# A change to a kernel

A Trainium2 kernel in raw Bass. Each change is traced through the code before it is run; then its result is given, and at the end why.

## The inputs

From the reference program:

~~~python
D_MODEL = 2048
BATCH = 1
SEQ = 256
DEPTH = 1
MEM_LEN = 256
GRID_W = 64
N_MIXERS = 4
GROUP_W = D_MODEL // N_MIXERS
ML_HEADS = 4
ML_DH = GROUP_W // ML_HEADS
ML_CHUNK = 64
ML_CONV = 3
HG_HEADS = 4
HG_DK = GROUP_W // HG_HEADS
HG_CHUNK = 16
FN_GROUPS = 4
FN_CH = GROUP_W // FN_GROUPS
NA_HEADS = 8
NA_DH = GROUP_W // NA_HEADS
NA_KH = 8
NA_KW = 16
XA_HEADS = 4
XA_DH = D_MODEL // XA_HEADS
MOE_GROUPS = 4
MOE_PER_GROUP = 8
MOE_EXPERTS = MOE_GROUPS * MOE_PER_GROUP
MOE_TOPK = 2
MOE_FF = D_MODEL // 4
MOE_BLOCK = 128
EPS = 1e-6
F32 = jnp.float32
IN_SIZES = (GROUP_W, GROUP_W, GROUP_W, GROUP_W, 4 * ML_HEADS,
            GROUP_W, GROUP_W, GROUP_W, GROUP_W, GROUP_W,
            GROUP_W,
            GROUP_W, GROUP_W, GROUP_W)
IN_W = 13 * GROUP_W + 4 * ML_HEADS
kernel_name = 'hybrid_parallel_heads_hmoe_encoder'
_drawn_inputs = setup_inputs
def setup_inputs(seed: int = 0) -> dict:
    key = jax.random.key(seed)
    ks = jax.random.split(key, 24)
    nrm = lambda k, shape, scale: jax.random.normal(k, shape, F32) * scale
    gain = lambda k, shape: 1.0 + 0.02 * jax.random.normal(k, shape, F32)
    gate_base = jnp.tile(jnp.concatenate([jnp.zeros((ML_HEADS,), F32), jnp.linspace(3.0, 6.0, ML_HEADS, dtype=F32)]), 2)
    dsc = D_MODEL ** -0.5
    return {
        'x': nrm(ks[0], (BATCH, SEQ, D_MODEL), 1.0),
        'mem': nrm(ks[1], (BATCH, MEM_LEN, D_MODEL), 1.0),
        'norm_mix': gain(ks[2], (DEPTH, D_MODEL)),
        'norm_cross': gain(ks[3], (DEPTH, D_MODEL)),
        'norm_ffn': gain(ks[4], (DEPTH, D_MODEL)),
        'norm_final': gain(ks[5], (D_MODEL,)),
        'norm_mem': gain(ks[6], (D_MODEL,)),
        'w_in': nrm(ks[7], (DEPTH, D_MODEL, IN_W), dsc),
        'mlstm_conv': nrm(ks[8], (DEPTH, ML_CONV, 2 * GROUP_W), ML_CONV ** -0.5),
        'mlstm_gate_bias': gate_base[None, :] + nrm(ks[9], (DEPTH, 4 * ML_HEADS), 0.1),
        'hgrn_lower_bound': nrm(ks[10], (DEPTH, GROUP_W), 0.1),
        'na_rpb': nrm(ks[11], (DEPTH, NA_HEADS, 2 * NA_KH - 1, 2 * NA_KW - 1), 0.05),
        'group_gain': gain(ks[12], (DEPTH, D_MODEL)),
        'w_out': nrm(ks[13], (DEPTH, D_MODEL, D_MODEL), dsc),
        'xa_wq': nrm(ks[14], (DEPTH, D_MODEL, D_MODEL), dsc),
        'xa_wk': nrm(ks[15], (DEPTH, D_MODEL, D_MODEL), dsc),
        'xa_wv': nrm(ks[16], (DEPTH, D_MODEL, D_MODEL), dsc),
        'xa_wo': nrm(ks[17], (DEPTH, D_MODEL, D_MODEL), dsc),
        'moe_router_group': nrm(ks[18], (DEPTH, D_MODEL, MOE_GROUPS), dsc),
        'moe_router_expert': nrm(ks[19], (DEPTH, D_MODEL, MOE_EXPERTS), dsc),
        'moe_w1': nrm(ks[20], (DEPTH, MOE_EXPERTS, D_MODEL, MOE_FF), dsc),
        'moe_w3': nrm(ks[21], (DEPTH, MOE_EXPERTS, D_MODEL, MOE_FF), dsc),
        'moe_w2': nrm(ks[22], (DEPTH, MOE_EXPERTS, MOE_FF, D_MODEL), MOE_FF ** -0.5),
    }
def setup_inputs(seed=0):
    import zlib
    import numpy as np
    out = dict(_drawn_inputs(seed))
    spreads = {}
    factors = {'norm_cross': 8.0, 'norm_final': 7.543, 'norm_mem': 8.0, 'na_rpb': 2.695, 'norm_ffn': 8.0}
    for name, (base, spread) in spreads.items():
        noise = np.random.default_rng([zlib.crc32(name.encode()), seed]).standard_normal(out[name].shape)
        drawn = base * np.exp(spread * noise) if base else spread * noise
        out[name] = jnp.asarray(drawn.astype(out[name].dtype))
    for name, factor in factors.items():
        out[name] = (out[name] * factor).astype(out[name].dtype)
    return out
~~~

## The kernel

This version passes the check below. Parts that the changes do not touch are left out, as marked.

~~~python
from contextlib import ExitStack
import numpy as np
import concourse.bass as bass
from concourse import mybir
ALU = mybir.AluOpType
ACT = mybir.ActivationFunctionType
AX = mybir.AxisListType
F32 = mybir.dt.float32
I32 = mybir.dt.int32
U32 = mybir.dt.uint32
U8 = mybir.dt.uint8
F32R = mybir.dt.float32r
P = 128
D = 2048
KT = D // P
T = 256
NT = T // P
GW = 512
NH = 4
CH = 4
# ... lines 21 to 23 left out
NE = 32
NG = 4
PG = NE // NG
# ... lines 27 to 32 stand in the diff
EPS = 1e-6
GRID_W = 64
NA_H = 8
NA_D = 64
# ... lines 37 to 40 left out
XA_D = D // XA_H
NEG = -1.0e30
LOWEST = -3.0e38
W_IN = [
    ("mq", True, 0, 1.0), ("mk", True, 512, 1.0), ("mv", False, 1024, 1.0), ("mo", False, 1536, 1.0),
    ("hq", True, 2064, 1.0), ("hff", True, 2576, 1.0), ("hfb", True, 3088, 1.0), ("hi", False, 3600, 1.0),
    ("hg", False, 4112, 1.0), ("fu", True, 4624, 1.0), ("nq", True, 5136, NA_D ** -0.5), ("nk", True, 5648, 1.0),
# ... lines 48 to 50 left out
G_IN = len(W_IN)
# ... lines 52 to 80 left out
    before = (c[:, None] < c[None, :]) * 1.0
# ... lines 82 to 117 left out
def load_order():
    order = []
# ... lines 120 to 148 left out
def program(nc, ins, out, dbg=None):
    dbg = dbg or {}
    with ExitStack() as ctx:
# ... lines 152 to 156 left out
        arena = Arena(sb("arena", [P, 202 * 256]))
        extra = Arena(sb("extra", [P, 16 * 256]))
# ... lines 159 to 165 left out
        st = sb("stats", [P, 64])
        hmask = sb("hmask", [P, 2 * (HG_LEVELS - 1) * P], U8).rearrange("p (d l t) -> p d l t", d=2, t=P)
        ps = ctx.enter_context(nc.psum_tensor("ps", [P, 8, 512], F32))
# ... lines 169 to 229 left out
        down_ev, pick = arena(101.5, 512), arena(200, T)
        fgain, sq_out = arena(56, D), arena(152, 1024)
        hn = arena(64, NT, D)
        hg = arena(120, NT, D)
        DONE = ((0, 0), (1, 0), (0, 1), (1, 1))
        sel = arena(103.5, NT, EB)
        xe = [arena(48, KT, EB), arena(50, KT, EB)]
        sg, hT = arena(201.5, ECH, EB), arena(201, ECH, EB)
# ... lines 238 to 241 left out
        before, ones = routec[:, 0:P], routec[:, P:2 * P]
# ... lines 243 to 263 left out
        slot_kib = [kib + 8 * k for kib in (202, 104, 120, 152, 184, 80, 16, 32, 136, 168) for k in range(0, 2, UNIT)]
        order = load_order()
        unit_of = {unit: at for at, unit in enumerate(order)}
# ... lines 267 to 273 stand in the diff
            first = i - i % UNIT
            return unit_of[(n, m, first)] % len(slot_kib) if isinstance(n, int) and n < NE else last_units[(m, first)]
        def piece(n, m, i, many=1):
# ... lines 277 to 282 stand in the diff
            if len(shape) == 2:
                return vv.rearrange("p (a b) -> p a b", b=shape[1])
            if len(shape) == 3:
                return vv.rearrange("p (a b c) -> p a b c", b=shape[1], c=shape[2])
            return vv
        S = {}
        for n in ["xt_in0", "xt_in1", "x0_in", "x_in", "mem_in", "mem_t_in", "front_in", "cmix_in", "cdft_in", "cmask_in", "wg_in",
                  "bias_in0", "bias_in1", "wr_in", "fgain_in", "out_done",
# ... lines 291 to 295 left out
                  "hp_act", "hp_dve", "h_sub", "h_exp", "h_mulq", "h_mulk", "h_pe", "h_cp", "h_o", "h_oev",
                  "na_s", "na_m", "na_max", "na_p", "na_r", "na_t", "na_tev", "na_o", "na_y", "y_done",
                  "xs_pe", "xs_max", "xs_p", "xs_diag", "xs_t", "xs_tev", "xs_o", "xs_oa", "xs_od",
# ... lines 299 to 305 stand in the diff
        block = ctx.enter_context(nc.Block())
        w_src = {G_WK: "xa_wk", G_WV: "xa_wv", G_WO: "w_out", G_WQ: "xa_wq", G_XO: "xa_wo"}
        g1, g3, g2 = ins["moe_w1"][0], ins["moe_w3"][0], ins["moe_w2"][0]
        def split_chunk(g, i):
            return g * NCH + i, w_hi[0 if g < G_WO else 1]
        def dense_chunk(g, i):
            if g < G_IN:
                w, c0 = ins["w_in"][0], W_IN[g][2]
            else:
                base = G_IN + 4 * ((g - G_IN) // 4)
                w, c0 = ins[w_src[base]][0], 512 * (g - base)
            return w[i * CH * P:(i + 1) * CH * P, c0:c0 + 512].rearrange("(c p) n -> p c n", p=P)
        def of_expert(w, e):
            return w[e] if isinstance(e, int) else w[bass.ds(e, 1)].rearrange("a k n -> (a k) n")
        def expert_rows(e, m, i, many):
            if m < 2:
                return of_expert((g1, g3)[m], e).rearrange("(p k) n -> p k n", k=KT)[:, ECH * i:ECH * (i + many), :]
            rows_ = of_expert(g2, e).rearrange("(p c) d -> p c d", c=ECH)
            return rows_[:, i:i + many, :] if many > 1 else rows_[:, i, :]
        @block.sync
        def _(sp):
# ... lines 327 to 355 left out
            used = ("up_used0", "up_used1", "dn_used")
            def load_unit(at):
                n, m, i = order[at]
                parts, many = (2, 1) if at in IN_PARTS else (1, UNIT)
                for k in range(parts):
                    if at >= len(slot_kib):
                        was_n, was_m, was_i = order[at - len(slot_kib)]
# ... lines 363 to 369 stand in the diff
            load_dense(G_WO)
            sp.wait_ge(S["chunk_used"], G_WO * NCH)
            sp.dma_start(h, ins["x"][0].rearrange("(j p) d -> p j d", p=P)).then_inc(S["x_in"], 16)
# ... lines 373 to 382 left out
            for m in range(2):
                load_dense(G_XO + 2 + m)
                for at in (2 * m + 1, 2 * m + 2):
                    load_unit(at)
# ... lines 387 to 389 left out
            sp.wait_ge(S["chunk_used"], (G_XO + 4) * NCH)
            for at in range(7, len(order)):
# ... lines 392 to 402 stand in the diff
                for j in range(NT):
                    sp.wait_ge(S["fin_dve"], k * NT + (j + 1))
                    sp.wait_ge(S["fin_act"], k * NT + (j + 1))
                    sp.dma_start(out[0, j * P:(j + 1) * P, :], hg[:, j, :]).then_inc(S["out_done"], 16)
# ... lines 407 to 416 left out
        def _(pool):
# ... lines 418 to 420 left out
            for s in range(2 * HG_LEVELS):
# ... lines 422 to 424 left out
                pool.wait_ge(S["h_exp"], s + 1)
                if s >= 1:
# ... lines 427 to 444 stand in the diff
            def turn(n, src, part=range(KT // 2)):
                for kk in part:
# ... lines 447 to 573 left out
            last_in = lambda i: dense_split(G_IN - 1, W_IN[-1][1], split[G_IN], part=[i])
# ... lines 575 to 607 left out
            for s in range(2 * HG_LEVELS):
# ... lines 609 to 617 left out
                for hd in range(NH):
                    if lev < HG_LEVELS - 2:
                        for u in range(NT):
                            for half in range(2):
                                own = slice(half * 64, half * 64 + 64)
                                t_ = qk[:, hd, u * P + half * 64:u * P + half * 64 + 64]
                                last = mm(bank(b0 + u, NH, P)[own, hd, own], t_, t_, start=True, stop=True)
                    elif lev < HG_LEVELS - 1:
                        for u in range(NT):
                            t_ = qk[:, hd, u * P:(u + 1) * P]
# ... lines 628 to 807 left out
            def gather(n):
# ... lines 809 to 813 left out
                else:
                    pe.wait_ge(S["pick_all"], n - 1 if isinstance(n, int) else n)
# ... lines 816 to 819 left out
            def rank_rows(n):
                if not isinstance(n, int):
                    pe.wait_ge(S["xe_dve"], n + 1)
                elif n + 1 < NE:
                    pe.wait_ge(S["xe_dve"], n + 2)
                else:
                    pe.wait_ge(S["pick_all"], n)
                for j in range(NT):
                    of = rank1[:, n, j:j + 1] if isinstance(n, int) else over_rank[:, j:j + 1]
                    last = mm(ps[:, 5, j * P:(j + 1) * P], of.to_broadcast([P, P]), ident, start=True, stop=True)
                last.then_inc(S["row_pe"], 1)
            def arrived(n, m, i):
                if isinstance(n, int) and n < NE:
                    return 16 * landed[unit_of[(n, m, i - i % UNIT)]]
                return (n + (1 - NE + loads[slot_of(n, m, i)])) * 16
            def up(n, m, i, par):
# ... lines 836 to 840 left out
                pe.wait_ge(s_slot[slot_of(n, m, i)], arrived(n, m, i))
                for c in range(ECH):
                    last = mm(ps[EB * c:EB * (c + 1), m, :], xe[par][:, ECH * i + c, :], piece(n, m, i)[:, c, :],
                              start=(i == 0), stop=(i == ECH - 1))
                last.then_inc(S["up_used0" if m == 0 else "up_used1"], 1)
            def sums(n):
                if not (isinstance(n, int) and n == 0):
                    pe.wait_ge(S["e_h"], n)
                for m in range(2):
                    pe.wait_ge(S["ev_g" if m == 0 else "ev_u"], n + 1)
                    for c in range(ECH):
                        for own in HALVES:
                            last = mm(bank(2 + m, ECH, EB)[own, c, :], up_ev[:, m, c * P + own.start:c * P + own.stop], stack,
                                      start=True, stop=True)
                    last.then_inc(S["sum_g" if m == 0 else "sum_u"], 1)
            def down(n, i):
# ... lines 857 to 867 stand in the diff
                last.then_inc(S["dn_used"], 1)
            def comb(n, q, b0=6, behind=0, at=None):
# ... lines 870 to 877 stand in the diff
                    last = mm(ps[:, b0 + b, :], pick[rows_, j * P:(j + 1) * P], down_ev[rows_, :], start=True, stop=True)
                last.then_inc(S["c_pe"], 1)
            def products(n):
                sums(n)
                rank_rows(n)
                for i in range(ECH):
                    down(n, i)
            def block_n(n, back, par, then=True, counts=False):
                if counts:
                    pe.wait_ge(S["r_dve"], 4)
                    mm(ps[:, 7, 0:2 * OVB], ones, flat(ov_rhs), start=True, stop=True).then_inc(S["r_pe"], 1)
                if back is not None:
                    products(back)
                    if then:
                        gather(n + 1)
                for i in range(ECH):
                    up(n, 0, i, par)
                if back is None and then:
                    gather(n + 1)
                for i in range(ECH):
                    up(n, 1, i, par)
                    if back is not None:
                        comb(back, i)
            def finish_n(n):
                products(n)
                for q in range(4):
                    comb(n, q, 6 - 6 * (q % 2), 1, DONE[q])
            gather(0)
# ... lines 906 to 917 stand in the diff
        @block.scalar
        def _(act):
            fn = nc.scalar.activation
            steps, calls = [0], [0]
            def step(ins_):
                steps[0] += 1
                ins_.then_inc(S["act_step"], 1)
                act.wait_ge(S["act_step"], steps[0])
            def sqrt_table():
                fn(st[:, 60:61], ident[:, 0:1], ACT.Sqrt)
            def exp_table():
                fn(st[:, 60:61], ident[:, 0:1], ACT.Exp)
            def squares(src, to):
                sqrt_table()
                step(fn(to, src[:, 0, :], ACT.Square, accum_out=st[:, 0:1]))
                fn(to, src[:, 1, :], ACT.Square, accum_out=st[:, 1:2]).then_inc(S["sq_act"], 1)
            def rsqrt(w):
                calls[0] += 1
                act.wait_ge(S["var_dve"], calls[0])
                fn(st[:, 16:16 + w], st[:, 8:8 + w], ACT.Sqrt).then_inc(S["rs_act"], 1)
# ... lines 938 to 956 left out
            def high(g, part):
                for i in part:
# ... lines 959 to 962 left out
                    for u in range(2):
                        fn(hi_ring[(2 * n + u) % 4][:], ring_a[i][:, 2 * u:2 * u + 2, :], ACT.Copy).then_inc(S["w_hi"], 1)
            def dense_out(g, dst, scale=1.0):
# ... lines 966 to 968 left out
                fn(dst, ps[:, 2 * (g % 2), :] if len(dst.shape) == 2 else bank(2 * (g % 2), NH, P), ACT.Copy, scale=scale).then_inc(S["proj_a"], 1)
# ... lines 970 to 1020 left out
            def memory_hi(part):
                for n in part:
                    act.wait_ge(S["m_gain"], n + 1)
                    fn(split["mem"][0][:, CH * n:CH * (n + 1), :], mem_t[:, CH * n:CH * (n + 1), :], ACT.Copy).then_inc(S["m_hi"], 1)
            gates_f = [flat(buf[name]) for name in ("hff", "hfb")]
            for g in range(G_IN + 1):
# ... lines 1027 to 1030 left out
                if g == G_ML - 1:
                    act.wait_ge(S["gate_dve"], 3)
                    fn(gr[:, 2:4, :], gr[:, 2:4, :], ACT.Exp, scale=-1.0).then_inc(S["gate_act"], 1)
# ... lines 1034 to 1051 left out
                if g == G_IN - 1:
                    memory_hi((2, 3))
                    act.wait_ge(S["fn_pe"], 1)
                    fn(fa[:, 0].rearrange("p g c n -> p (g c n)"), flat(ps[:, 4:6, :]), ACT.Copy).then_inc(S["fn_act"], 1)
                    high(g, (2,))
                    act.wait_ge(S["yv_mo"], 1)
                    for j in range(NT):
                        fn(ysq[:, j, :], yml[:, j, :], ACT.Square, accum_out=st[:, j:j + 1]).then_inc(S["yv_sq"], 1)
                    for w in range(2):
                        fn(flat(htmp[w]), gates_f[w], ACT.Abs).then_inc(S["hp_act"], 1)
                    for w in range(2):
                        act.wait_ge(S["hp_act"], w + 1)
                        fn(flat(htmp[w]), flat(htmp[w]), ACT.Exp, scale=-1.0).then_inc(S["hp_act"], 1)
# ... lines 1065 to 1070 left out
                    fn(yfn[:, 0, :], ps[:, 6, :], ACT.Copy).then_inc(S["fn_act"], 1)
# ... lines 1072 to 1074 left out
                    for j in range(NT):
                        fn(ysq[:, j, :], yfn[:, j, :], ACT.Square, accum_out=st[:, 2 + j:3 + j]).then_inc(S["yv_sq"], 1)
# ... lines 1077 to 1085 left out
            fn(st[:, 24:28], st[:, 16:20], ACT.Exp, scale=-0.5).then_inc(S["yv_exp"], 1)
# ... lines 1087 to 1098 left out
            fn(y[:, 0, GW:2 * GW], ps[:, 4, :], ACT.Copy).then_inc(S["h_oev"], 1)
            for m in range(NA_H // 2 * NT):
# ... lines 1101 to 1106 left out
                for u in range(2):
                    fn(npr[:, u, :], ns[:, u, :], ACT.Exp, bias=st[:, 52 + u:53 + u], accum_out=st[:, 54 + u:55 + u]).then_inc(S["na_p"], 1)
# ... lines 1109 to 1113 left out
                fn(npt.rearrange("p u s t -> p (u s t)"), ps[:, 5, :], ACT.Copy).then_inc(S["na_tev"], 1)
# ... lines 1115 to 1145 left out
            def xa_exp(hd):
# ... lines 1147 to 1149 left out
                for j in range(NT):
                    fn(xp[hd][:, j, :], bank(4 + hd, NT, T)[:, j, :], ACT.Exp, bias=st[:, 52 + j:53 + j], scale=st[:, 62 + j:63 + j],
                       accum_out=st[:, 54 + j:55 + j]).then_inc(S["xs_p"], 1)
            def xa_turned(hd):
                act.wait_ge(S["xs_t"], hd + 1)
                fn(flat(xpt[hd]), ps[:, 4 + hd, :], ACT.Copy).then_inc(S["xs_tev"], 1)
            def xa_out_hi(hd):
                b0 = 2 - 2 * (hd % 2)
                act.wait_ge(S["xs_o"], hd + 1)
                fn(split[G_XO][0][:, 4 * hd:4 * hd + 4, :].rearrange("p c t -> p (c t)"), flat(ps[:, b0:b0 + 2, :]), ACT.Copy).then_inc(S["xs_oa"], 1)
# ... lines 1160 to 1179 left out
            def part_square(n, j):
                fn(arena(200, 512), h[:, j, GW * n:GW * (n + 1)], ACT.Square, accum_out=st[:, 44 + 4 * j + n:45 + 4 * j + n]).then_inc(S["sq_part"], 1)
# ... lines 1182 to 1201 left out
            def root_of(j):
                calls[0] += 1
                act.wait_ge(S["var_dve"], calls[0])
                fn(st[:, 16 + j:17 + j], st[:, 8 + j:9 + j], ACT.Sqrt).then_inc(S["rs_act"], 1)
            def normalised(j):
                act.wait_ge(S["rms_dve"], 2 + j)
                fn(hn[:, j, :], h[:, j, :], ACT.Copy, scale=st[:, 40 + j:41 + j]).then_inc(S["hn_act"], 1)
# ... lines 1209 to 1223 left out
            for j in range(NT):
                step(fn(gexp, logit[:, j, 0:NG], ACT.Exp, bias=negm[:, j:j + 1], scale=st[:, 40 + j:41 + j], accum_out=gsum[:, j:j + 1]))
            act.wait_ge(S["r_dve"], 3)
            fn(vdif, vdif, ACT.Exp).then_inc(S["r_act"], 1)
            def up_out(n, m):
                act.wait_ge(S["up_used0" if m == 0 else "up_used1"], n * ECH + ECH)
                if not (isinstance(n, int) and n == 0):
                    act.wait_ge(S["sum_g" if m == 0 else "sum_u"], n)
                fn(up_ev[:, m, :].rearrange("p (c q) -> p c q", c=ECH), ps[:, m, :].rearrange("p (q c) -> p c q", c=ECH), ACT.Copy).then_inc(S["ev_g" if m == 0 else "ev_u"], 1)
            def silu(n):
                act.wait_ge(S["sum_g"], n + 1)
# ... lines 1235 to 1277 stand in the diff
            first_block(0)
# ... lines 1279 to 1285 stand in the diff
                with act.If(b < nov):
                    act.wait_ge(S["out_done"], 16 * NT)
                    first_block(b + NE)
                    finish_n(b + NE, b + 1)
                    act.wait_ge(S["out_done"], b * (16 * NT) + 32 * NT)
                    fn(st[:, 60:61], ident[:, 0:1], ACT.Copy)
        @block.vector
        def _(dve):
            V = nc.vector
            steps, calls, norms = [0], [0], [0]
            def step(ins_):
                steps[0] += 1
                ins_.then_inc(S["dve_step"], 1)
                dve.wait_ge(S["dve_step"], steps[0])
            def rsqrt(w, inv):
                calls[0] += 1
                ss, var, root, r, t_ = st[:, 0:w], st[:, 8:8 + w], st[:, 16:16 + w], st[:, 24:24 + w], st[:, 32:32 + w]
                V.tensor_scalar(var, ss, inv, EPS, ALU.mult, ALU.add).then_inc(S["var_dve"], 1)
# ... lines 1304 to 1341 left out
            def dense_out(g, dst, scale=1.0):
                dve.wait_ge(S["chunk_used"], NCH * (g + 1))
                src = ps[:, 2 * (g % 2) + 1, :] if len(dst.shape) == 2 else bank(2 * (g % 2) + 1, NH, P)
                (V.tensor_copy(dst, src) if isinstance(scale, float) and scale == 1.0 else V.tensor_scalar(dst, src, scale, None, ALU.mult)).then_inc(S["proj_b"], 1)
            def dense_add(g, n):
                dve.wait_ge(S["chunk_used"], NCH * (g + 1))
                for j in range(NT):
                    hv = h[:, j, GW * n:GW * (n + 1)]
                    V.tensor_tensor(hv, ps[:, 2 * (g % 2) + j, :], hv, ALU.add).then_inc(S["proj_a" if j == 0 else "proj_b"], 1)
            def w_in_out(g, name, fm, _, scale):
# ... lines 1352 to 1357 left out
                V.scalar_tensor_tensor(buf[name], got, scale, bc_mid(x_rms, NH), ALU.mult, ALU.mult).then_inc(S["proj_b"], 1)
# ... lines 1359 to 1454 left out
            def memory_rows(part):
                for n in part:
                    at = mem_t[:, CH * n:CH * (n + 1), :]
                    V.tensor_tensor(at, at, bc_mid(mem_rms, CH), ALU.mult).then_inc(S["m_rows"], 1)
            def memory_gains(part):
                for n in part:
                    at = mem_t[:, CH * n:CH * (n + 1), :]
                    dve.wait_ge(S["m_rows"], n + 1)
                    V.tensor_tensor(at, at, bc_last(cols[:, 3 * KT + CH * n:3 * KT + CH * (n + 1)], T), ALU.mult).then_inc(S["m_gain"], 1)
# ... lines 1464 to 1469 left out
            for g in range(G_IN + 1):
# ... lines 1471 to 1504 left out
                if g == G_IN - 1:
# ... lines 1506 to 1517 left out
                    V.tensor_scalar(st[:, 8:12], st[:, 0:4], 1.0 / GW, EPS, ALU.mult, ALU.add).then_inc(S["yv_dve"], 1)
# ... lines 1519 to 1576 left out
            def first_norms():
                var, r, t_ = st[:, 8:12], st[:, 24:28], st[:, 32:36]
# ... lines 1579 to 1609 left out
            def newton(w):
                calls[0] += 1
                dve.wait_ge(S["rs_act"], calls[0])
                var, root, r, t_ = st[:, 8:8 + w], st[:, 16:16 + w], st[:, 24:24 + w], st[:, 32:32 + w]
# ... lines 1614 to 1617 left out
            def head_squares():
# ... lines 1619 to 1622 left out
                V.tensor_scalar(st[:, 8:8 + NT * NH], st[:, 0:NT * NH], 1.0 / P, EPS, ALU.mult, ALU.add).then_inc(S["var_dve"], 1)
# ... lines 1624 to 1630 left out
                step(V.tensor_tensor(yh, yh, buf["hg"], ALU.mult))
            def group_squares(m):
# ... lines 1633 to 1636 left out
                V.tensor_scalar(st[:, 8:8 + NT], st[:, 0:NT], 1.0 / GW, EPS, ALU.mult, ALU.add).then_inc(S["var_dve"], 1)
# ... lines 1638 to 1643 left out
            for m in range(NA_H // 2 * NT):
# ... lines 1645 to 1664 left out
                V.reciprocal(st[:, 44:46], st[:, 54:56]).then_inc(S["na_r"], 1)
# ... lines 1666 to 1668 left out
                for u in range(2):
                    c0 = 3 * GW + (2 * i + u) * NA_D
                    V.tensor_scalar(y[:, j, c0:c0 + NA_D], bank(6, 2, NA_D)[:, u, :], st[:, 44 + u:45 + u], None, ALU.mult).then_inc(S["na_y"], 1)
# ... lines 1672 to 1746 left out
            def last_add(j):
                hv = h[:, j, 3 * GW:4 * GW]
                V.tensor_tensor(hv, ps[:, 2 * ((G_XO + 3) % 2) + j, :], hv, ALU.add).then_inc(S["proj_a" if j == 0 else "proj_b"], 1)
# ... lines 1750 to 1756 left out
            def variance_of(j):
                dve.wait_ge(S["sq_part"], 7 + j)
                step(V.tensor_reduce(st[:, j:j + 1], st[:, 44 + 4 * j:48 + 4 * j], AX.X, ALU.add))
                V.tensor_scalar(st[:, 8 + j:9 + j], st[:, j:j + 1], 1.0 / D, EPS, ALU.mult, ALU.add).then_inc(S["var_dve"], 1)
            def inverse_of(j):
                calls[0] += 1
                var, root, r, t_ = (st[:, c + j:c + j + 1] for c in (8, 16, 24, 32))
# ... lines 1764 to 1767 left out
                V.scalar_tensor_tensor(st[:, 40 + j:41 + j], t_, 1.5, r, ALU.add, ALU.mult).then_inc(S["rms_dve"], 1)
# ... lines 1769 to 1807 left out
            def chosen(n, ranks):
                if not (isinstance(n, int) and n == 0):
                    dve.wait_ge(S["g_pe"], n)
                V.tensor_tensor(sel, bc_mid(iota1, NT), bc_last(ranks, EB), ALU.is_equal).then_inc(S["sel_dve"], 1)
            def ranks_of(n):
                return rank1[:, n, :] if isinstance(n, int) else rank1[:, bass.ds(n, 1), :].rearrange("p a j -> p (a j)")
            def weight_of(n, j):
                return weight[:, n, j:j + 1] if isinstance(n, int) else weight[:, bass.ds(n, 1), j]
            def tokens(n, par):
                dve.wait_ge(S["g_pe"], n + 1)
                if not isinstance(n, int):
                    dve.wait_ge(S["up_used1"], n * ECH - ECH)
                elif n >= 2:
                    dve.wait_ge(S["up_used1"], (n - 1) * ECH)
                V.transpose(xe[par], ps[:, 5, :].rearrange("p (q k) -> p k q", k=KT)).then_inc(S["xt_dve"], 1)
                dve.wait_ge(S["xt_dve"], n + 1)
                V.tensor_tensor(xe[par], xe[par], bc_last(ffn_gain, EB), ALU.mult).then_inc(S["xe_dve"], 1)
# ... lines 1825 to 1845 left out
            step(V.tensor_scalar(blocks, count, float(EB), None, ALU.is_gt))
            for k in range(2, OVK + 1):
                step(V.tensor_scalar(rtmp, count, float(k * EB), None, ALU.is_gt))
# ... lines 1849 to 1851 left out
            step(V.tensor_reduce(eid, rtmp, AX.X, ALU.add))
# ... lines 1853 to 1856 left out
            step(V.tensor_reduce(first, rtmp, AX.X, ALU.add))
            step(V.tensor_tensor(first, iotap, first, ALU.subtract))
            step(V.tensor_scalar(first, first, float(EB), float(EB), ALU.mult, ALU.add))
            for k, col_ in enumerate((eid, first)):
                last = V.tensor_scalar(ov_rhs[:, k, :], ident[:, 0:OVB], col_, None, ALU.mult)
            last.then_inc(S["r_dve"], 1)
# ... lines 1863 to 1880 stand in the diff
                picked(back)
                if then:
                    chosen(back + 2, ranks_of(back + 2))
                if then:
# ... lines 1885 to 1918 stand in the diff
            V.tensor_copy(table[0:1, 96:97], blk_in[0:1, NE - 1:NE])
            V.tensor_copy(over_first, ov[:, OVB:2 * OVB]).then_inc(S["tab_dve"], 1)
# ... lines 1921 to 1923 left out
            with dve.Fori(0, NE // 2 - 3) as e:
                block_n(e * 2 + 3, 1)
# ... lines 1926 to 1933 stand in the diff
                    n = b + NE
                    e = dve.value_load(table[0:1, bass.ds(b + 32, 1)], min_val=0, max_val=NE - 1)
# ... lines 1936 to 1939 left out
                    finish_n(n, e, b + 1)
# ... lines 1941 to 1962 left out
~~~

## The check

Each version is built for the chip and then run in the instruction-level simulator with its race detector on. The run must end, and the outputs must be finite and agree with the reference within bounds. A version can fail by a data race, a semaphore race, a deadlock, NaN or inf, wrong values, a read of memory that it has not written, or a refusal by the build. The simulator fills memory that was never written with NaN and refuses most reads of bytes that still belong to an earlier tile.

## Change 1, to the kernel above

~~~diff
--- before.py
+++ after.py
@@ -27,6 +27,7 @@
 ECH = 4
 UNIT = 2
 IN_PARTS = (10, 11)
+LAST = ((0, 512), (512, 512), (1024, 512), (1536, 256), (1792, 256))
 EB = 32
 OVK = -(-(T - EB) // EB)
 OVB = 2 * T // (EB + 1)
@@ -267,7 +268,7 @@
         loads = [0] * len(slot_kib)
         landed = []
         for at in range(len(order)):
-            loads[at % len(slot_kib)] += 2 if at in IN_PARTS else 1
+            loads[at % len(slot_kib)] += 2 if at in IN_PARTS else 0 if at >= len(order) - 2 else 1
             landed.append(loads[at % len(slot_kib)])
         last_units = {unit[1:]: unit_of[unit] % len(slot_kib) for unit in order if unit[0] == NE - 1}
         def slot_of(n, m, i):
@@ -277,6 +278,12 @@
             kib = slot_kib[slot_of(n, m, i)] + 8 * (i % UNIT)
             home, kib = (arena, kib) if kib < 202 else (extra, kib - 202)
             return home(kib, many * ECH, FF) if m < 2 else home(kib, many, D) if many > 1 else home(kib, D)
+        def last_weights(b):
+            w = LAST[b][1]
+            kib = slot_kib[(len(order) - 2 + (b > 1)) % len(slot_kib)] + (0, 8, 0, 8, 12)[b]
+            home, kib = (arena, kib) if kib < 202 else (extra, kib - 202)
+            return home(kib, ECH, w)
+        last_down = [down_ev, arena(156, 512)]
         def bank(b, *shape):
             w = int(np.prod(shape))
             vv = ps[:, b, 0:w]
@@ -299,7 +306,7 @@
                   "sq_part", "rms_dve", "hn_act", "sel_dve", "over_dve",
                   "xo_half", "r_pe", "r_dve", "r_act", "g_pe", "xt_dve", "row_pe", "tab_dve",
                   "xe_dve", "up_used0", "up_used1", "dn_used", "ev_g", "ev_u", "sum_g", "sum_u", "e_sg", "e_h",
-                  "ev_d", "pick_all", "c_pe", "c_add", "dn_last", "f_step", "f_sq", "f_var", "f_root", "f_inv", "f_gain", "fin_dve", "fin_act"]:
+                  "ev_d", "pick_all", "c_pe", "c_add", "last_in0", "last_in1", "last_in2", "last_in3", "last_in4", "last_dn", "last_d", "last_pe", "last_add", "last_sq", "f_step", "f_sq", "f_var", "f_root", "f_inv", "f_gain", "fin_dve", "fin_act"]:
             S[n] = sem(n)
         s_ring = [sem(f"ring_a{i}") for i in range(RING_A)]
         s_slot = [sem(f"slot{k}") for k in range(len(slot_kib))]
@@ -363,7 +370,8 @@
                         sp.wait_ge(S[used[was_m]], was_n * ECH + was_i + (k + 1 if parts == 2 else UNIT))
                     sp.dma_start(piece(n, m, i + k, many), expert_rows(n, m, i + k, many)).then_inc(s_slot[at % len(slot_kib)], 16)
             def load_over(e, n):
-                sp.wait_ge(S["dn_used"], n * ECH)
+                sp.wait_ge(S["dn_used"], n * ECH - ECH)
+                sp.wait_ge(S["last_dn"], len(LAST))
                 for m in range(3):
                     for i in range(0, ECH, UNIT):
                         sp.dma_start(piece(n, m, i, UNIT), expert_rows(e, m, i, UNIT)).then_inc(s_slot[slot_of(n, m, i)], 16)
@@ -392,11 +400,12 @@
                 if order[at] == (3, 0, 0):
                     sp.wait_ge(S["r_pe"], 1)
                     sp.dma_start(fgain, ins["norm_final"].rearrange("(a d) -> a d", a=1).to_broadcast([P, D])).then_inc(S["fgain_in"], 16)
-                if at == len(order) - 1:
+                if at >= len(order) - 2:
                     was_n, was_m, was_i = order[at - len(slot_kib)]
                     sp.wait_ge(S[used[was_m]], was_n * ECH + was_i + UNIT)
-                    sp.dma_start(piece(NE - 1, 2, 2), expert_rows(NE - 1, 2, 2, 1)).then_inc(S["dn_last"], 16)
-                    sp.dma_start(piece(NE - 1, 2, 3), expert_rows(NE - 1, 2, 3, 1)).then_inc(s_slot[at % len(slot_kib)], 16)
+                    for b in (0, 1) if at == len(order) - 2 else (2, 3, 4):
+                        c0, w = LAST[b]
+                        sp.dma_start(last_weights(b), of_expert(g2, NE - 1).rearrange("(p c) d -> p c d", c=ECH)[:, :, c0:c0 + w]).then_inc(S[f"last_in{b}"], 16)
                 else:
                     load_unit(at)
             def store(k):
@@ -427,18 +436,19 @@
                     pool.wait_ge(S["h_pe"], s)
                 nc.gpsimd.tensor_tensor(cut(hqk[s % 2]), cut(he[s % 2]), cut(buf["hff" if w == 0 else "hfb"]),
                                         ALU.mult).then_inc(S["h_mulk"], 1)
-            def gained(n):
-                for q in (0, 2):
-                    j = DONE[q][1]
-                    pool.wait_ge(S["c_add"], n * 4 + (q + 1))
-                    nc.gpsimd.tensor_tensor(hg[:, j, 0:1024], h[:, j, 0:1024], fgain[:, 0:1024], ALU.mult).then_inc(S["f_gain"], 1)
+            def gained(j):
+                nc.gpsimd.tensor_tensor(hg[:, j, 0:1024], h[:, j, 0:1024], fgain[:, 0:1024], ALU.mult).then_inc(S["f_gain"], 1)
             pool.wait_ge(S["fgain_in"], 16)
-            gained(NE - 1)
+            for j in range(NT):
+                pool.wait_ge(S["last_add"], NT + j + 1)
+                gained(j)
             pool.wait_ge(S["tab_dve"], 1)
             nov = pool.value_load(table[0:1, 96:97], min_val=0, max_val=OVB)
             with pool.Fori(0, OVB) as b:
                 with pool.If(b < nov):
-                    gained(b + NE)
+                    for q in (0, 2):
+                        pool.wait_ge(S["c_add"], b * 4 + (4 * (NE - 1) + q + 1))
+                        gained(DONE[q][1])
         @block.tensor
         def _(pe):
             mm = nc.tensor.matmul
@@ -857,11 +867,8 @@
                 if i == 0:
                     pe.wait_ge(S["e_h"], n + 1)
                     if not (isinstance(n, int) and n == 0):
-                        pe.wait_ge(S["ev_d"], n)
-                if isinstance(n, int) and n == NE - 1 and i == 2:
-                    pe.wait_ge(S["dn_last"], 16)
-                else:
-                    pe.wait_ge(s_slot[slot_of(n, 2, i)], arrived(n, 2, i))
+                        pe.wait_ge(S["ev_d"], n if isinstance(n, int) else n - 1)
+                pe.wait_ge(s_slot[slot_of(n, 2, i)], arrived(n, 2, i))
                 for b in range(4):
                     last = mm(ps[EB * b:EB * (b + 1), 4, :], hT[:, i, :], piece(n, 2, i)[:, b * 512:(b + 1) * 512],
                               start=(i == 0), stop=(i == ECH - 1))
@@ -870,8 +877,10 @@
                 u, j = (q // 2, q % 2) if at is None else at
                 if q == 0:
                     pe.wait_ge(S["pick_all"], n + 1)
-                    pe.wait_ge(S["ev_d"], n + 1)
-                if not (isinstance(n, int) and 4 * n + q <= behind):
+                    pe.wait_ge(S["ev_d"], n + 1 if isinstance(n, int) else n)
+                if not isinstance(n, int):
+                    pe.wait_ge(S["c_add"], n * 4 + (q - behind - 4))
+                elif 4 * n + q > behind:
                     pe.wait_ge(S["c_add"], n * 4 + (q - behind))
                 for b in range(2):
                     rows_ = slice(EB * (2 * u + b), EB * (2 * u + b + 1))
@@ -906,12 +915,44 @@
             block_n(0, None, 0)
             for n in range(1, NE):
                 block_n(n, n - 1, n % 2, then=(n < NE - 1), counts=(n == 1))
-            finish_n(NE - 1)
+            def last_products(b):
+                bank_, w = 4 + b % 2, LAST[b][1]
+                if b == 0:
+                    pe.wait_ge(S["e_h"], NE)
+                    pe.wait_ge(S["ev_d"], NE - 1)
+                elif b == 1:
+                    pe.wait_ge(S["pick_all"], NE)
+                else:
+                    pe.wait_ge(S["last_d"], b - 1)
+                pe.wait_ge(S[f"last_in{b}"], 16)
+                for i in range(ECH):
+                    last = mm(ps[EB * i:EB * (i + 1), bank_, 0:w], hT[:, i, :], last_weights(b)[:, i, :], start=True, stop=True)
+                last.then_inc(S["last_dn"], 1)
+            def last_comb(b, j):
+                w = LAST[b][1]
+                if j == 0:
+                    pe.wait_ge(S["last_d"], b + 1)
+                if b == 0:
+                    pe.wait_ge(S["pick_all"], NE)
+                    pe.wait_ge(S["c_add"], 4 * NE - 4)
+                elif b >= 2:
+                    pe.wait_ge(S["last_add"], NT * (b - 2) + j + 1)
+                mm(ps[:, 6 - 6 * (b % 2) + j, 0:w], pick[:, j * P:(j + 1) * P], last_down[b % 2][:, 0:w], start=True, stop=True).then_inc(S["last_pe"], 1)
+            sums(NE - 1)
+            rank_rows(NE - 1)
+            last_products(0)
+            for b in range(1, len(LAST)):
+                last_products(b)
+                for j in range(NT):
+                    last_comb(b - 1, j)
+            for j in range(NT):
+                last_comb(len(LAST) - 1, j)
             pe.wait_ge(S["tab_dve"], 1)
             nov = pe.value_load(table[0:1, 96:97], min_val=0, max_val=OVB)
             with pe.Fori(0, OVB) as b:
                 with pe.If(b < nov):
-                    pe.wait_ge(S["c_add"], b * 4 + 4 * NE)
+                    pe.wait_ge(S["c_add"], b * 4 + (4 * NE - 4))
+                    pe.wait_ge(S["last_add"], NT * len(LAST))
                     gather(b + NE)
                     block_n(b + NE, None, 0, then=False)
                     finish_n(b + NE)
@@ -1235,43 +1276,74 @@
                 if not (isinstance(n, int) and n == 0):
                     act.wait_ge(S["e_h"], n)
                 fn(flat(sg), flat(bank(2, ECH, EB)), ACT.Silu).then_inc(S["e_sg"], 1)
-            def down_out(n):
-                act.wait_ge(S["dn_used"], n * ECH + ECH)
-                if not (isinstance(n, int) and n == 0):
-                    act.wait_ge(S["c_pe"], n * 4)
+            def down_out():
                 fn(down_ev, ps[:, 4, :], ACT.Copy).then_inc(S["ev_d"], 1)
             def block_n(n, back):
                 if back is not None:
                     silu(back)
                 if back is not None:
-                    down_out(back)
+                    act.wait_ge(S["dn_used"], back * ECH + ECH)
+                    if not (isinstance(back, int) and back == 0):
+                        act.wait_ge(S["c_pe"], back * 4)
+                    down_out()
                 up_out(n, 0)
                 up_out(n, 1)
+            def root(j, k):
+                act.wait_ge(S["f_var"], k * NT + (j + 1))
+                fn(st[:, 16 + j:17 + j], st[:, 8 + j:9 + j], ACT.Sqrt).then_inc(S["f_root"], 1)
+            def scaled(j, k):
+                act.wait_ge(S["f_inv"], k * NT + (j + 1))
+                act.wait_ge(S["f_gain"], k * NT + (j + 1))
+                fn(hg[:, j, 0:1024], hg[:, j, 0:1024], ACT.Copy, scale=st[:, 24 + j:25 + j]).then_inc(S["fin_act"], 1)
+            def last_out(b):
+                w = LAST[b][1]
+                act.wait_ge(S["last_dn"], b + 1)
+                if b == 0:
+                    act.wait_ge(S["c_pe"], 4 * NE - 4)
+                elif b >= 2:
+                    act.wait_ge(S["last_pe"], NT * (b - 1))
+                fn(last_down[b % 2][:, 0:w], ps[:, 4 + b % 2, 0:w], ACT.Copy).then_inc(S["last_d"], 1)
+            def last_squares(b):
+                c0, w = LAST[b]
+                for j in range(NT):
+                    act.wait_ge(S["last_add"], NT * b + j + 1)
+                    if NT * b + j:
+                        act.wait_ge(S["last_sq"], NT * b + j)
+                    fn(sq_out[:, 0:w], h[:, j, c0:c0 + w], ACT.Square, accum_out=st[:, 44 + 5 * j + b:45 + 5 * j + b]).then_inc(S["last_sq"], 1)
+            def last_n():
+                silu(NE - 1)
+                sqrt_table()
+                last_out(0)
+                for b in range(1, len(LAST)):
+                    last_out(b)
+                    last_squares(b - 1)
+                last_squares(len(LAST) - 1)
+                for j in range(NT):
+                    root(j, 0)
+                    scaled(j, 0)
             def finish_n(n, k):
                 silu(n)
                 sqrt_table()
-                down_out(n)
+                act.wait_ge(S["dn_used"], n * ECH)
+                act.wait_ge(S["c_pe"], n * 4 - 4)
+                act.wait_ge(S["last_pe"], NT * len(LAST))
+                down_out()
                 def square(q):
                     u, j = DONE[q]
-                    act.wait_ge(S["c_add"], n * 4 + (q + 1))
-                    if not (isinstance(k, int) and q == 0):
-                        act.wait_ge(S["f_sq"], k * 4 + q)
+                    act.wait_ge(S["c_add"], n * 4 + (q - 3))
+                    if q == 0:
+                        act.wait_ge(S["f_root"], k * NT)
+                    else:
+                        act.wait_ge(S["f_sq"], k * 4 + (q - 4))
                     fn(sq_out, h[:, j, 1024 * u:1024 * (u + 1)], ACT.Square, accum_out=st[:, 44 + q:45 + q]).then_inc(S["f_sq"], 1)
-                def root(j):
-                    act.wait_ge(S["f_var"], k * NT + (j + 1))
-                    fn(st[:, 16 + j:17 + j], st[:, 8 + j:9 + j], ACT.Sqrt).then_inc(S["f_root"], 1)
-                def scaled(j):
-                    act.wait_ge(S["f_inv"], k * NT + (j + 1))
-                    act.wait_ge(S["f_gain"], k * NT + (j + 1))
-                    fn(hg[:, j, 0:1024], hg[:, j, 0:1024], ACT.Copy, scale=st[:, 24 + j:25 + j]).then_inc(S["fin_act"], 1)
                 square(0)
                 square(1)
-                root(0)
+                root(0, k)
                 square(2)
                 square(3)
-                scaled(0)
-                root(1)
-                scaled(1)
+                scaled(0, k)
+                root(1, k)
+                scaled(1, k)
             def first_block(n):
                 up_out(n, 0)
                 up_out(n, 1)
@@ -1279,7 +1351,7 @@
             block_n(1, 0)
             with act.Fori(2, NE) as e:
                 block_n(e, e - 1)
-            finish_n(NE - 1, 0)
+            last_n()
             act.wait_ge(S["tab_dve"], 1)
             nov = act.value_load(table[0:1, 96:97], min_val=0, max_val=OVB)
             with act.Fori(0, OVB) as b:
@@ -1863,18 +1935,21 @@
             def gating(n):
                 dve.wait_ge(S["e_sg"], n + 1)
                 dve.wait_ge(S["sum_u"], n + 1)
-                if not (isinstance(n, int) and n == 0):
+                if not isinstance(n, int):
+                    dve.wait_ge(S["last_dn"], len(LAST))
+                    dve.wait_ge(S["dn_used"], n * ECH - ECH)
+                elif n >= 1:
                     dve.wait_ge(S["dn_used"], n * ECH)
                 V.tensor_tensor(flat(hT), flat(bank(3, ECH, EB)), flat(sg), ALU.mult).then_inc(S["e_h"], 1)
-            def picked(n):
+            def picked(n, past=None):
                 dve.wait_ge(S["row_pe"], n + 1)
                 if not (isinstance(n, int) and n == 0):
-                    dve.wait_ge(S["c_pe"], n * 4)
+                    dve.wait_ge(S["c_add"], n * 4 if past is None else n * 4 - 4)
                 V.tensor_scalar(pick, ps[:, 5, 0:T], row1, None, ALU.is_equal).then_inc(S["pick_all"], 1)
             def add(n, e, q, b0=6, at=None):
                 u, j = (q // 2, q % 2) if at is None else at
                 hv = h[:, j, 1024 * u:1024 * (u + 1)]
-                dve.wait_ge(S["c_pe"], n * 4 + (q + 1))
+                dve.wait_ge(S["c_pe"], n * 4 + (q + 1 if at is None else q - 3))
                 V.scalar_tensor_tensor(hv, flat(ps[:, b0:b0 + 2, :]), weight_of(e, j), hv, ALU.mult, ALU.add).then_inc(S["c_add"], 1)
             def block_n(back, par, then=True):
                 gating(back)
@@ -1885,34 +1960,50 @@
                     tokens(back + 2, par)
                 for q in range(4):
                     add(back, back, q)
+            def inverse(j, k, step_f):
+                var, root, r, t_ = (st[:, c + j:c + j + 1] for c in (8, 16, 24, 32))
+                dve.wait_ge(S["f_root"], k * NT + (j + 1))
+                step_f(V.reciprocal(r, root))
+                step_f(V.tensor_tensor(t_, r, r, ALU.mult))
+                step_f(V.scalar_tensor_tensor(t_, t_, -0.5, var, ALU.mult, ALU.mult))
+                V.scalar_tensor_tensor(r, t_, 1.5, r, ALU.add, ALU.mult).then_inc(S["f_inv"], 1)
+                dve.wait_ge(S["f_inv"], k * NT + (j + 1))
+                V.scalar_tensor_tensor(hg[:, j, 1024:], h[:, j, 1024:], r, fgain[:, 1024:], ALU.mult, ALU.mult).then_inc(S["fin_dve"], 1)
+            def last_n():
+                gating(NE - 1)
+                picked(NE - 1)
+                for b, (c0, w) in enumerate(LAST):
+                    for j in range(NT):
+                        hv = h[:, j, c0:c0 + w]
+                        dve.wait_ge(S["last_pe"], NT * b + j + 1)
+                        V.scalar_tensor_tensor(hv, ps[:, 6 - 6 * (b % 2) + j, 0:w], weight_of(NE - 1, j), hv, ALU.mult, ALU.add).then_inc(S["last_add"], 1)
+                for j in range(NT):
+                    dve.wait_ge(S["last_sq"], NT * (len(LAST) - 1) + j + 1)
+                    step(V.tensor_reduce(st[:, j:j + 1], st[:, 44 + 5 * j:49 + 5 * j], AX.X, ALU.add))
+                    V.tensor_scalar(st[:, 8 + j:9 + j], st[:, j:j + 1], 1.0 / D, EPS, ALU.mult, ALU.add).then_inc(S["f_var"], 1)
+                    if j == 0:
+                        dve.wait_ge(S["fgain_in"], 16)
+                    inverse(j, 0, step)
             def finish_n(n, e, k):
                 gating(n)
-                picked(n)
+                dve.wait_ge(S["last_add"], NT * len(LAST))
+                picked(n, NE)
                 def variance(j):
-                    dve.wait_ge(S["f_sq"], k * 4 + (2 * j + 2))
+                    dve.wait_ge(S["f_sq"], k * 4 + (2 * j - 2))
                     step_f(V.tensor_tensor(st[:, j:j + 1], st[:, 44 + 2 * j:45 + 2 * j], st[:, 45 + 2 * j:46 + 2 * j], ALU.add))
                     V.tensor_scalar(st[:, 8 + j:9 + j], st[:, j:j + 1], 1.0 / D, EPS, ALU.mult, ALU.add).then_inc(S["f_var"], 1)
-                def inverse(j):
-                    var, root, r, t_ = (st[:, c + j:c + j + 1] for c in (8, 16, 24, 32))
-                    dve.wait_ge(S["f_root"], k * NT + (j + 1))
-                    step_f(V.reciprocal(r, root))
-                    step_f(V.tensor_tensor(t_, r, r, ALU.mult))
-                    step_f(V.scalar_tensor_tensor(t_, t_, -0.5, var, ALU.mult, ALU.mult))
-                    V.scalar_tensor_tensor(r, t_, 1.5, r, ALU.add, ALU.mult).then_inc(S["f_inv"], 1)
-                    dve.wait_ge(S["f_inv"], k * NT + (j + 1))
-                    V.scalar_tensor_tensor(hg[:, j, 1024:], h[:, j, 1024:], r, fgain[:, 1024:], ALU.mult, ALU.mult).then_inc(S["fin_dve"], 1)
                 n_step = [0]
                 def step_f(ins_):
                     n_step[0] += 1
                     ins_.then_inc(S["f_step"], 1)
-                    dve.wait_ge(S["f_step"], k * (2 * 4) + n_step[0])
+                    dve.wait_ge(S["f_step"], k * (2 * 4) + (n_step[0] - 8))
                 for q in range(3):
                     add(n, e, q, 6 - 6 * (q % 2), DONE[q])
                 variance(0)
                 add(n, e, 3, 0, DONE[3])
-                inverse(0)
+                inverse(0, k, step_f)
                 variance(1)
-                inverse(1)
+                inverse(1, k, step_f)
             dve.wait_ge(S["r_pe"], 3)
             ov = ps[:, 7, 0:2 * OVB]
             V.tensor_copy(table[0:1, 32:32 + OVB], ov[0:1, 0:OVB])
@@ -1926,8 +2017,7 @@
                 block_n(e * 2 + 4, 0)
             block_n(NE - 3, 1)
             block_n(NE - 2, 0, False)
-            dve.wait_ge(S["fgain_in"], 16)
-            finish_n(NE - 1, NE - 1, 0)
+            last_n()
             nov = dve.value_load(table[0:1, 96:97], min_val=0, max_val=OVB)
             with dve.Fori(0, OVB) as b:
                 with dve.If(b < nov):
~~~

### Trace

1. The diff, hunk by hunk.
 - `LAST`: five column pieces of D.
 - `loads`: the last two units count 0.
 - `last_weights`, `last_down`: views in the last two slots, and arena 156.
 - Semaphores: ten `last_*` names in, `dn_last` out.
 - `load_over`: waits `dn_used` and `last_dn`.
 - SP tail: five column DMAs on `last_in0`..`last_in4`.
 - Pool `gained`: per j, after `last_add` or `c_add`.
 - PE `down`, `comb`: register forms shifted by one block.
 - PE tail: `last_products` on banks 4/5, `last_comb` on 6/7 and 0/1.
 - ACT: `last_out`, `last_squares`, `last_n`, and shifted waits in `finish_n`.
 - DVE: `gating`, `picked`, `add`, `inverse`, `last_n`, `finish_n`.

2. Slots. `range(0, 2, UNIT)` with UNIT 2 gives one k, so there are 10 slots of 16 KiB. With six units per expert the order has 192 units (`load_order` is left out). Units 190 and 191 use slots 0 (KiB 202, in `extra`) and 1 (KiB 104). Pieces 0 and 1 take 4·512·4 = 8 KiB each in slot 0; pieces 2, 3 and 4 take 8, 4 and 4 KiB in slot 1. Both fill 16 KiB exactly. SP waits for the use of units 180 and 181 before writing. Each piece has its own semaphore waited to 16, which is the Trainium skill's rule of one semaphore per buffer in flight ("DMA: Bandwidth & Descriptors").

3. Do `loads` and `arrived` still agree? Slots 0 and 1 no longer receive an increment for the last unit. An overflow block n=32 waits `(32 + 1 - 32 + loads) * 16`, one more load than the main count, and `load_over` supplies it. They agree.

4. Does the arithmetic of the tail hold? `last_products` puts chunk i in PSUM partitions 32i..32i+31 with `start=True, stop=True`: one quadrant each, so no clear reaches another chunk. `last_comb` contracts all 128 partitions of `pick` against `last_down`, which adds the four partials. The old code used `pick[rows_]` from each 32-row band, so the bands hold the same selection. The sum is the down product gathered to tokens.

5. Tail banks. Bank 4 is free at `ev_d >= 31`; bank 5 at `pick_all >= 32`; banks 0/1 after `sums` has waited `ev_g` and `ev_u`; banks 6/7 at `c_add >= 124`. Piece 2 on bank 4 waits `last_d >= 1` and piece 3 on bank 5 waits `last_d >= 2`. `last_comb(2, j)` waits `last_add >= j + 1` before it reuses 6/7. Each reuse follows its reader.

6. Staging. `last_down[1]` at KiB 156..158 and `sq_out` at 152..156 lie in slot 3, whose last unit is 183 (expert 30). ACT writes after `last_dn`, which PE issues behind those matmuls; the skill's TensorE page has matmuls complete in program order. `last_out(2)` waits `last_pe >= 2`, both readers of piece 0. This closes.

7. Statistics. Columns 44+5j+b cover 44..48 and 49..53. DVE waits `last_sq >= 9`, then 10, against five pieces times two, in order b then j. Pool's `last_add >= 2 + j + 1` is piece 1 for row block j, which completes columns 0..1023. These counts match.

8. ACT's loop. `block_n(e, e - 1)` under `act.Fori(2, NE)` has a register n. Its waits are now written inline, `back * ECH + ECH` and `back * 4`, so the ordinary meaning survives for a register index there. PE's main blocks use Python `range`, so the register forms in PE's `down` and `comb` belong to overflow blocks only.

9. DVE's `gating` now reads:
 `if not isinstance(n, int):` then `dve.wait_ge(S["last_dn"], len(LAST))` and `dve.wait_ge(S["dn_used"], n * ECH - ECH)`.
 Question: is a non-integer n always an overflow block on this engine? The printed DVE main loop is `with dve.Fori(0, NE // 2 - 3) as e:` with `block_n(e * 2 + 3, 1)` and `block_n(e * 2 + 4, 0)`. `block_n(back, par, then=True)` begins with `gating(back)`. So n is a loop expression, not a Python integer, for blocks 3 to 28. `ranks_of` confirms that such values take the `bass.ds` path.

10. Running the first trip: e=0, n=3. DVE waits `e_sg >= 4`, `sum_u >= 4`, then `last_dn >= 5`. `last_dn` is incremented only in PE's `last_products`, reached after every `block_n(n, n - 1, ...)` up to n=31 and then `sums(NE - 1)` and `rank_rows(NE - 1)`.

11. Can PE get there? In PE's `block_n(4, 3, ...)`, `products(3)` calls `down(3, 0)`, which waits `e_h >= 4`. The fourth `e_h` increment is the `tensor_tensor` behind DVE's wait in step 10. DVE waits for `last_dn` from PE, and PE waits for `e_h` from DVE. No other printed line increments either one.

12. Can the wait be skipped or already met? Semaphores start from zero here and `last_dn` has no earlier increment. The branch is chosen while the code is built, and `Fori` runs 13 trips, so trip one always reaches it. The cycle is closed. In `picked` the overflow case is chosen by `past` and in `add` by `at`, so those two keep correct waits in the main loop; only `gating` uses the type.

13. Remaining places. `load_over` waits `dn_used >= 124` at n=32 plus `last_dn >= 5`, correct after 31 ordinary blocks. `finish_n` on DVE uses `k * 8 + (n_step - 8)` with k = b+1, starting at 1, correct. The semaphore total cannot be formed, since many names are left out.

14. Weighing: the tail's spaces, banks and counts hold. The certain fault is the DVE wait on `last_dn` inside the main loop at block 3, which PE can satisfy only after `e_h` has passed 4. It occurs on every schedule, ahead of any overflow or tail code. The forecast is a deadlock between the vector and tensor engines, with scalar, sync and Pool stalling behind them.

Verdict before the run: it deadlocks (chance of passing: 3 in 100).

### Result

The version deadlocked.

~~~text
DeadlockException: Deadlock detected!
simulate(): machine quiescent with 7 timeline(s) still parked — deadlock:
  Core 0: PE waits for DVE, DVE waits for PE.
  The program has branches, so an instruction said to be still to come may never run.
  Core 0: PE is stuck at I-7275 (EventSemaphore, just before kernel.py:873): e_h (Sem216) is 3 and must be >= 4. DVE I-13341 (TensorTensor, kernel.py:1943) would add 1, but comes 1 instruction after I-13746, where DVE is stuck; 5 more instructions would add to it.
  Core 0: DVE is stuck at I-13746 (FusedRegOps, just before kernel.py:1943): last_dn (Sem226) is 0 and must be >= 5. PE I-10377 (Matmult, kernel.py:929) would add 1, but comes 2459 instructions after I-7275, where PE is stuck; 4 more instructions would add to it.
  Core 0: ACT is stuck at I-11590 (EventSemaphore, just before kernel.py:1280): dn_used (Sem210) is 12 and must be >= 16. PE I-7279 (Matmult, kernel.py:873) would add 1, but comes 4 instructions after I-7275, where PE is stuck; 115 more instructions would add to it.
  Core 0: SP is stuck at I-416 (DMACopy, kernel.py:371): dn_used (Sem210) is 12 and must be >= 14. PE I-7279 (Matmult, kernel.py:873) would add 1, but comes 4 instructions after I-7275, where PE is stuck; 115 more instructions would add to it.
  Core 0: PL is stuck at I-867 (TensorTensor, kernel.py:440): last_add (Sem229) is 0 and must be >= 3. DVE I-13508 (TensorScalarPtr, kernel.py:1979) would add 1, but comes 68 instructions after I-13746, where DVE is stuck; 9 more instructions would add to it.
~~~

## Trying a fix

Steps 9 to 12 found it: at `gating(3)` DVE waits for `last_dn` 5 at 0, while PE needs `e_h` 4 at 3. Only overflow calls may take that wait, so `finish_n` must say so explicitly. `picked` and `add` already do.

~~~diff
--- before.py
+++ after.py
@@ -1933,11 +1933,11 @@
                 last = V.tensor_scalar(ov_rhs[:, k, :], ident[:, 0:OVB], col_, None, ALU.mult)
             last.then_inc(S["r_dve"], 1)
-            def gating(n):
+            def gating(n, past=False):
                 dve.wait_ge(S["e_sg"], n + 1)
                 dve.wait_ge(S["sum_u"], n + 1)
-                if not isinstance(n, int):
+                if past:
                     dve.wait_ge(S["last_dn"], len(LAST))
                     dve.wait_ge(S["dn_used"], n * ECH - ECH)
-                elif n >= 1:
+                elif not (isinstance(n, int) and n == 0):
                     dve.wait_ge(S["dn_used"], n * ECH)
                 V.tensor_tensor(flat(hT), flat(bank(3, ECH, EB)), flat(sg), ALU.mult).then_inc(S["e_h"], 1)
@@ -1986,5 +1986,5 @@
                     inverse(j, 0, step)
             def finish_n(n, e, k):
-                gating(n)
+                gating(n, True)
                 dve.wait_ge(S["last_add"], NT * len(LAST))
                 picked(n, NE)
~~~

Block 3 now waits `dn_used >= 12`, the value the message shows, so `e_h` reaches 4 and the loop proceeds. Overflow block 32 keeps `dn_used >= 124` and `last_dn >= 5`, both reachable. The tail has not run yet: its reuse of slot 3 for staging, its bank hand-offs and the shifted overflow counts could hide a race. On the printed lines they agree, so a pass is likely. Chance of passing: 85 in 100.

The patched version passed the check.

The run confirms that the cycle is gone and that the main tail passes; it does not show whether an overflow block ran, and the patched version was not run on a chip. The patch cures the fault: the flag selects the overflow waits, and main blocks regain their old `dn_used` count. In the main blocks it adds no order beyond the earlier kernel's; in the overflow blocks it keeps the waits of the change, and it gives up no part of the change. The printed code shows no other place to mend.

## Why change 1 failed

A Python type test inside a builder function separates a loop expression from a Python integer, not one loop from another. The code shows this: both DVE's main `Fori` and its overflow `Fori` hand `gating` a non-integer n. Before the change the test only exempted `n == 0`, so every other block took the same wait and the two loops needed no telling apart.

A chip would hang too (not run): the Trainium skill's hang guide lists unsatisfiable semaphore waits as a cause.

The trace in hindsight. The forecast was right, by the real cause. Step 9 decided it by asking who else passes a non-integer n, and steps 10 to 12 closed the cycle; these hold. Steps 2 and 6 rest on `load_order`, which is left out, for the 192 units and for slot 3's last user.

The failing run never reached the tail, so it settles nothing about steps 3 to 7 and the counts of step 13. The patched version keeps the tail lines and passed the check, which settles the main tail for the simulator. Whether that run entered an overflow block is not shown, so the overflow counts of steps 3 and 13 rest on reading.

To carry over. When a change gives a Python type test a new meaning, list every caller on that engine: here DVE's main `Fori` also passes a non-integer index, though PE's main loop does not, so a wait meant for the overflow blocks landed in the main loop.
